# A change to a kernel

A Trainium2 kernel in raw Bass. Each change is traced through the code before it is run; then its result is given, and at the end why.

## The inputs

From the reference program:

~~~python
D_MODEL = 1024
BATCH = 1
SEQ = 512
DEPTH = 2
N_MIXERS = 2
EPS = 1e-6
M_HEADS = 8
M_QK_DIM = D_MODEL // (2 * M_HEADS)
M_V_DIM = D_MODEL // M_HEADS
M_CHUNK = 64
GATE_CAP = 15.0
M_IN = 2 * M_HEADS * M_QK_DIM + M_HEADS * M_V_DIM + D_MODEL + 2 * M_HEADS
A_HEAD_DIM = 64
A_Q_HEADS = D_MODEL // A_HEAD_DIM
A_KV_HEADS = 2
A_GROUP = A_Q_HEADS // A_KV_HEADS
WINDOW = 128
A_BLOCK = 128
A_IN = (A_Q_HEADS + 2 * A_KV_HEADS) * A_HEAD_DIM
D_FF = int(math.ceil(8 * D_MODEL / 3 / 128)) * 128
CONV_W = 3
N_MLSTM_LAYERS = (DEPTH + 1) // 2
N_ATTN_LAYERS = DEPTH // 2
kernel_name = "hybrid_mlstm_swa_sink_convffn"
_drawn_inputs = setup_inputs
def setup_inputs(seed: int = 0) -> dict:
    key = jax.random.key(seed)
    ks = jax.random.split(key, 24)
    nrm = lambda k, shape, s: jax.random.normal(k, shape, jnp.float32) * s
    LM, LA = N_MLSTM_LAYERS, N_ATTN_LAYERS
    f_bias = jnp.broadcast_to(jnp.linspace(3.0, 6.0, M_HEADS), (LM, M_HEADS)) + nrm(ks[2], (LM, M_HEADS), 0.1)
    i_bias = nrm(ks[3], (LM, M_HEADS), 0.1)
    gain = lambda k: 1.0 + nrm(k, (DEPTH, D_MODEL), 0.02)
    return {
        "x": nrm(ks[0], (BATCH, SEQ, D_MODEL), 1.0),
        "m_w_in": nrm(ks[1], (LM, D_MODEL, M_IN), D_MODEL ** -0.5),
        "m_gate_bias": jnp.stack([i_bias, f_bias], axis=1),
        "m_head_norm": 1.0 + nrm(ks[4], (LM, M_HEADS * M_V_DIM), 0.02),
        "m_w_out": nrm(ks[5], (LM, M_HEADS * M_V_DIM, D_MODEL), (M_HEADS * M_V_DIM) ** -0.5),
        "a_w_in": nrm(ks[6], (LA, D_MODEL, A_IN), D_MODEL ** -0.5),
        "a_b_in": nrm(ks[7], (LA, A_IN), 0.02),
        "a_sinks": nrm(ks[8], (LA, A_Q_HEADS), 0.5),
        "a_w_out": nrm(ks[9], (LA, A_Q_HEADS * A_HEAD_DIM, D_MODEL), (A_Q_HEADS * A_HEAD_DIM) ** -0.5),
        "a_b_out": nrm(ks[10], (LA, D_MODEL), 0.02),
        "norm_mix_pre": gain(ks[11]),
        "norm_mix_post": gain(ks[12]),
        "norm_ffn_pre": gain(ks[13]),
        "norm_ffn_post": gain(ks[14]),
        "f_w_up": nrm(ks[15], (DEPTH, D_MODEL, 2 * D_FF), D_MODEL ** -0.5),
        "f_conv_w": nrm(ks[16], (DEPTH, CONV_W, D_FF), CONV_W ** -0.5),
        "f_conv_b": nrm(ks[17], (DEPTH, D_FF), 0.02),
        "f_w_down": nrm(ks[18], (DEPTH, D_FF, D_MODEL), D_FF ** -0.5),
    }
def setup_inputs(seed=0):
    import zlib
    import numpy as np
    out = dict(_drawn_inputs(seed))
    spreads = {}
    factors = {'m_head_norm': 2.68, 'a_sinks': 7.666, 'norm_ffn_post': 3.2, 'f_conv_b': 3.316}
    for name, (base, spread) in spreads.items():
        noise = np.random.default_rng([zlib.crc32(name.encode()), seed]).standard_normal(out[name].shape)
        drawn = base * np.exp(spread * noise) if base else spread * noise
        out[name] = __import__('jax').numpy.asarray(drawn.astype(out[name].dtype))
    for name, factor in factors.items():
        out[name] = (out[name] * factor).astype(out[name].dtype)
    return out
~~~

## The kernel

This version passes the check below. Parts that the changes do not touch are left out, as marked.

~~~python
from contextlib import ExitStack
import concourse.bass as bass
from concourse import mybir
F32 = mybir.dt.float32
F32R = mybir.dt.float32r
BF16 = mybir.dt.bfloat16
ALU = mybir.AluOpType
ACT = mybir.ActivationFunctionType
P = 128
EPS = 1e-6
GATE_CAP = 15.0
MASKED = -1.0e30
# ... lines 13 to 15 left out
def trunk(nc, x, x_turned, columns, m_w_in, m_gate_bias, m_w_out, a_w_in, a_sinks, a_w_out,
          a_b_out, norm_mix_pre, norm_mix_post, norm_ffn_pre, norm_ffn_post, f_w_up, f_w_down, out):
    S, D = x.shape[1], x.shape[2]
    NB = S // P
    KT = D // P
    FF = f_w_down.shape[1]
    FT = FF // P
    MH = m_gate_bias.shape[2]
    DK, DV = D // (2 * MH), D // MH
    DH = 64
    QH = a_sinks.shape[1]
    KVH = (a_w_in.shape[2] // DH - QH) // 2
    HALF = 512
    ROWS = 2 * MH
    NS = 2 * NB
    HG = MH // 2
    AG = 4
    ASTEPS = QH // AG
    assert NB == 4 and KT == 8 and FT == 22 and MH == 8 and DV == P and DK == 64 and KVH == 2
    QK_UNITS, V_UNITS, O_UNITS = 2 * MH * DK // P, MH * DV * D // (P * D), D // P
# ... lines 36 to 38 left out
    G_V = 1 + QK_UNITS
    G_O = G_V + V_UNITS
    G_MOUT = G_O + O_UNITS
# ... lines 42 to 66 left out
        return counted(max(users, default=-1))
    def counted(g):
        return g + 1 + CREDIT
    with ExitStack() as ctx:
        def sb(name, shape, dt=F32):
            return ctx.enter_context(nc.sbuf_tensor(name, shape, dt))
        def sem(name):
            return ctx.enter_context(nc.semaphore(name))
        ps = ctx.enter_context(nc.psum_tensor("ps", [P, 8, HALF], F32))
# ... lines 76 to 83 left out
        arena = sb("arena", [P, 64 * 256 + 40])
        KB = 256
        ident = sb("ident", [P, P])
        causal = sb("causal", [P, P])
        ones = sb("ones", [P, 1])
# ... lines 89 to 94 stand in the diff
        VECS = 2 * 4 * FT + MH + A_UNITS
        vecs = sb("vecs", [P, VECS])
        g_col = sb("g_col", [P, KT])
        rs_col = sb("rs_col", [P, NB])
        u_all = [g[:].rearrange("p (h t) -> p h t", h=MH) for g in (g_post, g_pre)]
# ... lines 100 to 102 left out
        gate_b = sb("gate_b", [P, 2])
        hn_half = sb("hn_half", [P, MH])
        gt = sb("gt", [P, NB, 4, MH])
# ... lines 106 to 112 stand in the diff
        sink = sb("sink", [P, QH])
        asm = sb("asm", [P, 2, 6, AG])
        DV1 = DV + 1
        V = NB * MH * DV1
        v_tok = arena[:, 0:V].rearrange("p (c h v) -> p c h v", c=NB, h=MH)
        o_sig = arena[:, V:V + 16 * KB].rearrange("p (k t) -> p k t", k=KT)
        rows = arena[0:MH, V:V + 16 * KB].rearrange("p (r t) -> p r t", r=8)
        zrow = rows[:, 5]
        Q = V + 16 * KB
        qk_t = arena[:, Q:Q + 16 * KB].rearrange("p (k t) -> p k t", k=QK_UNITS)
        gated = arena[:, Q:Q + 4 * KB].rearrange("p (k t) -> p k t", k=KT)
# ... lines 124 to 133 stand in the diff
        va = arena[:, 20 * KB:22 * KB].rearrange("p (c f) -> p c f", c=NB)
        sc = arena[:, 22 * KB:30 * KB].rearrange("p (b j k) -> p b j k", b=2, j=AG)
        p_t = arena[:, 30 * KB:46 * KB].rearrange("p (b j k) -> p b j k", b=4, j=AG)
        b_out = arena[:, 60 * KB:64 * KB]
        hid = arena[:, 0:44 * KB].rearrange("p (f t) -> p f t", f=FT)
        cv = arena[:, 44 * KB:48 * KB].rearrange("p (b t) -> p b t", b=2)
        tmp = arena[:, 48 * KB:52 * KB]
        zn = arena[:, 52 * KB:60 * KB].rearrange("p (b f) -> p b f", b=2)
# ... lines 142 to 148 stand in the diff
        gate_sum = arena[0:40, Q + 7 * HALF:Q + 8 * HALF]
        hid_pair = [[w[:, 2, j * HALF:(j + 1) * HALF] for w in (w_hi, w_lo)] for j in range(2)]
        raw_in = [sem(f"raw_in{i}") for i in range(4)]
        w_hi_done, w_lo_done, w_used = sem("w_hi_done"), sem("w_lo_done"), sem("w_used")
        x_in = [sem(f"x_in{i}") for i in range(NB)]
        gain_in = sem("gain_in")
        vec_in, const_in, bout_in = sem("vec_in"), sem("const_in"), sem("bout_in")
        xt_in = [sem(f"xt_in{i}") for i in range(1 + KT // 2)]
        g_col_in, w_first_in, wg_in = sem("g_col_in"), sem("w_first_in"), sem("wg_in")
        first_hi, even_hi, even_lo = sem("first_hi"), sem("even_hi"), sem("even_lo")
        x_hi, x_lo, x_sq, sum_done = sem("x_hi"), sem("x_lo"), sem("x_sq"), sem("sum_done")
        ss_mm, rs_done, os_done, oh_mm = sem("ss_mm"), sem("rs_done"), sem("os_done"), sem("oh_mm")
        out_done = sem("out_done")
        half_sq, half_bias, yg_done = sem("half_sq"), sem("half_bias"), sem("yg_done")
        pool_done = sem("pool_done")
        act_chain, dve_chain = sem("act_chain"), sem("dve_chain")
        y_done, rs_post, rs_pre = sem("y_done"), sem("rs_post"), sem("rs_pre")
        yb_done, h_done = sem("yb_done"), sem("h_done")
        zn_done, zt_done, z_hi, z_lo = sem("zn_done"), sem("zt_done"), sem("z_hi"), sem("z_lo")
        cv0, cv1, cv2 = (sem(n) for n in ("cv0", "cv1", "cv2"))
        silu_done, hid_done = sem("silu_done"), sem("hid_done")
# ... lines 170 to 175 stand in the diff
        row_ready = sem("row_ready")
        row_act = sem("row_act")
        e_raw, e_exp, st_mm, w_done, n_mm, num_done, c_done, sq_done = (
            sem(n) for n in ("e_raw", "e_exp", "st_mm", "w_done", "n_mm", "num_done",
                             "c_done", "sq_done"))
        o_tanh, o_done = sem("o_tanh"), sem("o_done")
        fac_dve, fac_act = sem("fac_dve"), sem("fac_act")
        hs_done, ht_mm, gated_done, op_hi, op_lo = (
            sem(n) for n in ("hs_done", "ht_mm", "gated_done", "op_hi", "op_lo"))
        va_mm, va_done, s_mm, mx_done, p_done, pt_mm, pt_done, pv_mm, o_hi, o_lo = (
            sem(n) for n in ("va_mm", "va_done", "s_mm", "mx_done", "p_done", "pt_mm", "pt_done",
                             "pv_mm", "o_hi", "o_lo"))
        pn_done = sem("pn_done")
        qb_mm = sem("qb_mm")
        t_mm, t_hi, t_lo, inv_done = sem("t_mm"), sem("t_hi"), sem("t_lo"), sem("inv_done")
# ... lines 191 to 196 left out
        def products(n):
            last = [G_MOUT + KT, G_DOWN[0] + FT, G_AOUT + KT, G_DOWN[1] + FT][n // NB] - 1
            return (w_used, counted(last)) if n % NB == NB - 1 else (y_done, n - n // NB + 1)
# ... lines 200 to 209 left out
                    ("pre", NB - 1), ("turn", NB - 1, 0), ("turn", NB - 1, 1)]
        AT_STEPS = NB * ASTEPS
        WORK = [[w for w in block_work(s) if w[1] >= 0] for s in range(AT_STEPS + 1)]
# ... lines 213 to 221 stand in the diff
        def a_bank(n):
            return (0, 1, 2, 3, 2, 3, 5, 6, 7, 5)[n]
        def pair(s, j):
# ... lines 225 to 232 left out
        def _(sp):
# ... lines 234 to 237 left out
            def load_free(g):
                last = [q for q in range(g) if SLOT[q] % 4 == SLOT[g] % 4 and DMAS[q]]
                if last:
                    sp.wait_ge(w_lo_done, counted(last[-1]))
            def gains(post, pre):
                if post is not None:
                    nc.sync.dma_start(g_post[:], post.partition_broadcast(P)).then_inc(gain_in, 16)
                if pre is not None:
                    nc.sync.dma_start(g_pre[:], pre.partition_broadcast(P)).then_inc(gain_in, 16)
# ... lines 247 to 260 left out
            sp.wait_ge(pool_done, 1)
# ... lines 262 to 267 left out
            nc.sync.dma_start(sink[:], a_sinks[0].partition_broadcast(P)).then_inc(const_in, 16)
            nc.sync.dma_start(vecs[:], columns[:, KT:]).then_inc(vec_in, 16)
            for n in range(FIRST, QK_UNITS):
                g = g_qk(n)
# ... lines 272 to 279 stand in the diff
                load_free(G_V + n)
                load(G_V + n, w_k[:, 2 * kp:2 * kp + 2, VC + half * HALF:VC + (half + 1) * HALF],
                     raw[:, SLOT[G_V + n] % 4].rearrange("p (k c) -> p k c", k=2))
            OC = VC + MH * DV
            for n in range(O_UNITS):
                load_free(G_O + n)
                load(G_O + n, w_k[:, :, OC + n * P:OC + (n + 1) * P],
                     raw[:, SLOT[G_O + n] % 4].rearrange("p (k c) -> p k c", k=KT))
# ... lines 288 to 297 stand in the diff
                for j in range(4):
                    load_free(up + j)
                    tile = FT * (j % 2) + j // 2
                    load(up + j, w_up[:, :, tile * P:(tile + 1) * P],
                         raw[:, j].rearrange("p (k c) -> p k c", k=KT))
                with sp.Fori(1, FT // 2) as i:
                    for j in range(4):
                        sp.wait_ge(w_lo_done, i * 4 + counted(up + j - 4))
# ... lines 306 to 311 left out
                with sp.Fori(1, (FT - TAIL) // 2) as i:
                    for j in range(2):
                        sp.wait_ge(w_lo_done, i * 2 + counted(down + j - 2))
# ... lines 315 to 320 left out
            sp.wait_ge(zn_done, NB)
# ... lines 322 to 348 left out
            for b in range(NB):
                for half in range(2 if b == NB - 1 else 1):
                    hs = slice(half * HALF, (half + 1) * HALF) if b == NB - 1 else slice(0, D)
                    sp.wait_ge(h_done, 3 * NB + b + half + 1)
                    nc.sync.dma_start(out[0, b * P:(b + 1) * P, hs], h[:, b, hs]).then_inc(out_done, 16)
            sp.wait_ge(out_done, 16 * (NB + 1))
        @block.gpsimd
        def _(pool):
            nc.gpsimd.memset(ones[:], 1.0).then_inc(w_used, CREDIT)
# ... lines 358 to 374 left out
            nc.gpsimd.tensor_scalar(hn_half[:], head_norm, 0.5, None, ALU.mult).then_inc(pool_done, 1)
# ... lines 376 to 379 left out
            pool.wait_ge(row_ready, 2)
            nc.gpsimd.dma_start(u_dram.ap().rearrange("c h t -> h c t"),
                                u_rows[:].rearrange("h (c t) -> h c t", t=P)).then_inc(u_out, 16)
# ... lines 383 to 397 stand in the diff
                pool.wait_ge(w_lo_done, counted(G_AIN + n - 1))
                nc.gpsimd.tensor_tensor(w_lo[:, s], raw[:, s % 4], w_hi[:, s].bitcast(F32),
                                        ALU.subtract).then_inc(w_lo_done, 1)
            for s in range(AT_STEPS):
                b, lo = s % 2, P if s < ASTEPS else 0
                pool.wait_ge(inv_done, s + 1)
                nc.gpsimd.tensor_tensor(sc[:, b, :, lo:], sc[:, b, :, lo:],
                                        asm[:, b, 5].unsqueeze(2).to_broadcast([P, AG, 2 * P - lo]),
                                        ALU.mult).then_inc(pn_done, 1)
        @block.scalar
        def _(act):
            chain = [0]
            def link(ins):
                chain[0] += 1
                ins.then_inc(act_chain, 1)
                act.wait_ge(act_chain, chain[0])
            def split_hi(g):
                s = SLOT[g]
                act.wait_ge(raw_in[s % 4], landed(g))
                act.wait_ge(w_used, freed(g))
                nc.scalar.copy(w_hi[:, s], raw[:, s % 4]).then_inc(w_hi_done, 1)
# ... lines 419 to 423 left out
            def norm_post(n, b, bank, biased=False):
# ... lines 425 to 427 left out
                else:
                    act.wait_ge(*products(n))
# ... lines 430 to 448 left out
            for k in range(KT):
                m, cols = k // 2, slice(k % 2 * HALF, (k % 2 + 1) * HALF)
# ... lines 451 to 467 left out
            nc.scalar.activation(rs_row, rs_row, ACT.Exp, scale=-0.5).then_inc(rs_done, 1)
            link(nc.scalar.activation(rs_col[:], ps[:, 7, 0:NB], ACT.Ln, scale=1.0 / D, bias=eps_col[:, 0:1]))
            nc.scalar.activation(rs_col[:], rs_col[:], ACT.Exp, scale=-0.5).then_inc(rs_done, 1)
# ... lines 471 to 478 left out
            nc.scalar.activation(rows[:, 2], rows[:, 1], ACT.Ln, scale=1.0, bias=1.0)\
                .then_inc(row_act, 1)
            nc.scalar.preload_act_table_set(EXP_TANH_SET)
            act.wait_ge(row_ready, 2)
            for c in range(NB):
                cs = slice(c * P, (c + 1) * P)
                nc.scalar.activation(rows[:, 5, cs], rows[:, 4, cs], ACT.Exp,
                                     bias=u_rows[:, (c + 1) * P - 1:(c + 1) * P])
                nc.scalar.activation(rows[:, 6, cs], u_rows[:, cs], ACT.Exp,
                                     bias=decay[:, 0, c:c + 1])
            nc.scalar.activation(decay[:, 2], decay[:, 1], ACT.Exp)
# ... lines 490 to 499 stand in the diff
            for n in range(V_UNITS + 1):
                split_hi(G_V + n)
            act.wait_ge(gt_done, 1)
            def gated_hi(c, half):
                act.wait_ge(gated_done, 2 * c + half + 1)
                ks = slice(4 * half, 4 * half + 4)
                nc.scalar.copy(act_hi[:, ks, c * P:(c + 1) * P], gated[:, ks]).then_inc(op_hi, 1)
            def rms_heads(n, cols):
                act.wait_ge(fac_dve, n)
                link(nc.scalar.activation(fac[:, 1, cols], fac[:, 1, cols], ACT.Ln, scale=1.0 / DV,
# ... lines 510 to 544 stand in the diff
            for k in range(6, KT):
                split_hi(G_MOUT + k)
            for half in range(2):
# ... lines 548 to 566 left out
            def ffn(l):
                up, down = G_UP[l], G_DOWN[l]
                def hi_pair(i, t):
                    for q in range(2):
# ... lines 571 to 573 left out
                        act.wait_ge(w_used, i * 4 + counted(g - 4))
                        nc.scalar.copy(w_hi[:, 4 + s], raw[:, s]).then_inc(w_hi_done, 1)
                def conv(i, t):
                    f = i * 2 + t
                    act.wait_ge(w_used, i * 4 + counted(up + 2 * t))
                    nc.scalar.activation(cv[:, t], ps[:, 2 * t], ACT.Identity,
                                         scale=taps[l][:, 2, bass.ds(f, 1)],
# ... lines 581 to 650 left out
            def probs(s):
                b, blk = s % 2, s // ASTEPS
                lo = P if blk == 0 else 0
# ... lines 654 to 658 left out
            def turned(s):
                b, blk = s % 4, s // ASTEPS
                act.wait_ge(pt_mm, s + 1)
                lo = P if blk == 0 else 0
# ... lines 663 to 714 left out
        def _(dve):
            chain = [0]
            def link(ins):
                chain[0] += 1
                ins.then_inc(dve_chain, 1)
                dve.wait_ge(dve_chain, chain[0])
            def split_lo(g):
                s = SLOT[g]
                dve.wait_ge(w_hi_done, g + 1)
                nc.vector.tensor_tensor(w_lo[:, s], raw[:, s % 4], w_hi[:, s].bitcast(F32),
                                        ALU.subtract).then_inc(w_lo_done, 1)
# ... lines 726 to 761 left out
            for k in range(KT):
                m, cols = k // 2, slice(k % 2 * HALF, (k % 2 + 1) * HALF)
# ... lines 764 to 771 left out
                if k >= 1:
                    if k >= 2:
                        dve.wait_ge(sum_done, k - 1)
                    nc.vector.tensor_tensor(sq_sum, sq_sum, sq_new[:, k % 2], ALU.add).then_inc(sum_done, 1)
# ... lines 776 to 784 left out
            dve.wait_ge(w_used, counted(G_GATE))
            link(nc.vector.tensor_copy(gate_lo, ps[64:104, 5]))
            link(nc.vector.tensor_tensor(gate_sum, ps[0:40, 5], gate_lo, ALU.add))
            dve.wait_ge(rs_done, 1)
# ... lines 789 to 795 stand in the diff
            link(nc.vector.tensor_scalar(rows[:, 0], rows[:, 0], GATE_CAP, None, ALU.mult))
            link(nc.vector.tensor_scalar(rows[:, 1], rows[:, 2], -1.0, None, ALU.mult))
            link(nc.vector.tensor_tensor_scan(rows[:, 3], rows[:, 1], rows[:, 0], 0.0, ALU.add, ALU.max))
            for c in range(NB):
                cs = slice(c * P, (c + 1) * P)
# ... lines 801 to 814 left out
            dve.wait_ge(row_act, 2)
            dve.wait_ge(pool_done, 8)
            nc.vector.tensor_tensor(dsel[:], decay[:, 2].unsqueeze(1).to_broadcast([MH, MH, NB]),
                                    ident[0:MH, 0:MH].unsqueeze(2).to_broadcast([MH, MH, NB]),
                                    ALU.mult).then_inc(dsel_done, 1)
            dve.wait_ge(tr_mm, 1)
            link(nc.vector.tensor_copy(gt[:].rearrange("p c q h -> p (c q h)"), ps[:, 0, 0:NB * 4 * MH]))
# ... lines 822 to 831 stand in the diff
                                        ps[:, 4 + b].rearrange("p (h v) -> p h v", v=DV),
                                        rs_col[:, b:b + 1], None, ALU.mult).then_inc(v_done, 1)
            for n in range(2, V_UNITS):
# ... lines 835 to 848 left out
            dve.wait_ge(gt_done, 1)
            for b in range(NB):
                if b == 1:
                    split_lo(G_O)
                copy_v(1, b)
            def scale_o(s, ready, lo=0, hi=S):
# ... lines 855 to 908 stand in the diff
                link(nc.vector.reciprocal(fac[:, 0, cols], dm[:, c0:c1].rearrange("p c h -> p (c h)")))
                link(nc.vector.tensor_tensor(fac[:, 2, cols], fac[:, 0, cols], fac[:, 0, cols], ALU.mult))
                nc.vector.tensor_tensor(fac[:, 1, cols], fac[:, 2, cols],
                                        s2[:, c0:c1].rearrange("p c h -> p (c h)"),
                                        ALU.mult).then_inc(fac_dve, 1)
            def finish_factors(n, c0, c1):
                cols = slice(c0 * MH, c1 * MH)
                dve.wait_ge(fac_act, n)
                link(nc.vector.tensor_tensor(fac[:, 0, cols], fac[:, 0, cols], fac[:, 1, cols], ALU.mult))
            def scale_heads(c):
                hv = v_tok[:, c, :, 0:DV]
                f = fac[:, 0, c * MH:(c + 1) * MH].unsqueeze(2).to_broadcast([P, MH, DV])
                nc.vector.tensor_tensor(hv, hv, f, ALU.mult).then_inc(hs_done, 1)
            def gate_heads(c, half):
# ... lines 923 to 927 left out
                nc.vector.tensor_tensor(gated[:, ks], ps[:, 2 * (c % 2) + half]
                                        .rearrange("p (k t) -> p k t", t=P),
                                        o_sig[:, ks, c * P:(c + 1) * P], ALU.mult).then_inc(gated_done, 1)
            def gated_lo(c, half):
                dve.wait_ge(op_hi, 2 * c + half + 1)
                ks = slice(4 * half, 4 * half + 4)
                nc.vector.tensor_tensor(act_lo[:, ks, c * P:(c + 1) * P], gated[:, ks],
# ... lines 935 to 961 stand in the diff
            gate_heads(0, 1)
            scale_o(NS - 1, (w_used, counted(G_O + NS - 1)), S // 2, S)
            split_lo(G_MOUT + 3)
# ... lines 965 to 1001 left out
            def ffn(l):
# ... lines 1003 to 1029 left out
                def lo_hid(n):
                    dve.wait_ge(hid_hi, l * FT + n + 1)
                    j = n - (FT - TAIL)
                    hi, lo = (act_hi[:, j], act_lo[:, j]) if j >= 0 else hid_pair[n]
# ... lines 1034 to 1114 left out
            def masked_max(s):
                b, blk = s % 2, s // ASTEPS
                lo = P if blk == 0 else 0
# ... lines 1118 to 1120 left out
                for j in range(AG):
                    _, t, g = pair(s, j)
# ... lines 1123 to 1201 left out
        def _(pe):
# ... lines 1203 to 1221 left out
            def first_units(k):
                m, cols = k // 2, k % 2 * HALF
                pe.wait_ge(x_hi, k + 1)
                pe.wait_ge(*rounded(k))
                for n in range(FIRST):
                    cs = slice(cols + n * P, cols + (n + 1) * P)
                    nc.tensor.matmul(ps[:, n], w_hi[:, m, cs], act_hi[:, k], start=(k == 0), stop=False)
                pe.wait_ge(x_lo, k + 1)
                for n in range(FIRST):
                    cs = slice(cols + n * P, cols + (n + 1) * P)
                    nc.tensor.matmul(ps[:, n], w_hi[:, m, cs], act_lo[:, k], start=False, stop=False)
                pe.wait_ge(*((even_lo, m + 1) if k % 2 == 0 else (w_lo_done, counted(m))))
                for n in range(FIRST):
                    cs = slice(cols + n * P, cols + (n + 1) * P)
# ... lines 1236 to 1261 left out
            def v_unit(n):
# ... lines 1263 to 1283 left out
                ins.then_inc(w_used, 1)
            v_unit(0)
            pe.wait_ge(row_act, 2)
# ... lines 1287 to 1296 left out
            for n in range(2, V_UNITS):
                c = n - 2
                if c < NB:
                    if c >= 2:
                        pe.wait_ge(kw_done, c - 1)
                    else:
                        pe.wait_ge(pj_used, QK_UNITS)
                    for t in range(HG):
                        ins = nc.tensor.transpose(ps[:, 1 + c % 2, t * P:(t + 1) * P],
# ... lines 1306 to 1350 stand in the diff
                    ins = nc.tensor.transpose(ps[:, bank + k // 4, (k % 4) * P:(k % 4 + 1) * P],
                                              v_tok[:, c, k, 0:DV], ident[:])
                ins.then_inc(ht_mm, 1)
            pe.wait_ge(kw_done, NB)
            pe.wait_ge(gt_done, 1)
            keys(0)
            pe.wait_ge(v_done, 2 * NB)
            for s in range(NS):
                g = G_O + s
                pe.wait_ge(w_lo_done, counted(g))
                if s >= 2:
# ... lines 1362 to 1371 stand in the diff
                cs = slice(c * P, (c + 1) * P)
                for k in ks:
                    s = SLOT[g0 + k]
                    for half in range(2):
                        hs = slice(half * HALF, (half + 1) * HALF)
# ... lines 1377 to 1381 left out
                    if last:
                        ins.then_inc(w_used, 1)
                if not last and k == KT - 1:
                    ins.then_inc(y_done, 1)
            def out_block(c, bank, ks):
                for k in ks:
                    pe.wait_ge(op_lo, 2 * c + k // 4 + 1)
                    pe.wait_ge(w_lo_done, counted(G_MOUT + k))
                    out_part(c, bank, G_MOUT, [k], c == NB - 1)
            for c in range(NB):
# ... lines 1392 to 1395 left out
                bank = 4 + 2 * (c % 2)
# ... lines 1397 to 1403 left out
            def ffn(l, blocks_done, turn_last):
# ... lines 1405 to 1421 left out
                def down_part(s, pair, b, half, start, stop):
                    bs = slice(b * P, (b + 1) * P)
                    hs = slice(half * HALF, (half + 1) * HALF)
                    dst = ps[:, 2 * b + half]
                    hi, lo = pair
# ... lines 1427 to 1496 left out
            def scores(s):
# ... lines 1498 to 1501 left out
                lo = P if blk == 0 else 0
                for j in range(AG):
                    _, t, g = pair(s, j)
                    pr = slice(g * DH, (g + 1) * DH)
# ... lines 1506 to 1610 left out
def kernel(**inputs):
# ... lines 1612 to 1617 left out
    for name in _INS:
        a = np.ascontiguousarray(inputs[name])
        arrays[f"in_{name}"] = a
        args.append(nc.dram_tensor(f"in_{name}", a.shape, mybir.dt.from_np(a.dtype),
                                   kind="ExternalInput").ap())
# ... lines 1623 to 1627 left out
~~~

## The check

Each version is built for the chip and then run in the instruction-level simulator with its race detector on. The run must end, and the outputs must be finite and agree with the reference within bounds. A version can fail by a data race, a semaphore race, a deadlock, NaN or inf, wrong values, a read of memory that it has not written, or a refusal by the build. The simulator fills memory that was never written with NaN and refuses most reads of bytes that still belong to an earlier tile.

## Change 1, to the kernel above

~~~diff
--- before.py
+++ after.py
@@ -89,6 +89,7 @@
         band = sb("band", [P, 2 * P])
         u_rows = sb("u_rows", [MH, S])
         u_dram = nc.dram_tensor("u_dram", [NB, MH, P], F32, kind="Internal")
+        s_dram = nc.dram_tensor("s_dram", [MH, S], F32, kind="Internal")
         junk = sb("junk", [P, HG, P], BF16)
         stat = sb("stat", [P, 2, 4])
         eps_col = sb("eps_col", [P, 1])
@@ -106,7 +107,7 @@
         dm = sb("dm", [P, NB, MH])
         s2 = sb("s2", [P, NB, MH])
         fac = sb("fac", [P, 3, NB * MH])
-        dtmp = sb("dtmp", [P, HG])
+        dtmp = sb("dtmp", [P, MH])
         decay_own = sb("decay_own", [P, HG, NB])
         decay = sb("decay", [MH, 3, NB])
         dsel = sb("dsel", [MH, MH, NB])
@@ -124,10 +125,11 @@
         K = Q + 16 * KB
         kw = arena[:, K:K + 8 * KB].rearrange("p (c f) -> p c f", c=NB)
         E = K + 8 * KB
-        ew = arena[:, E:E + 4 * KB].rearrange("p (b t q) -> p b t q", b=2, t=HG)
+        ew = arena[:, E:E + 8 * KB].rearrange("p (b h q) -> p b h q", b=2, h=MH)
         I = E + 4 * KB
-        itmp = arena[:, I:I + HG * DV1].rearrange("p (t q) -> p t q", t=HG)
-        C = arena[:, I + HG * DV1:I + 2 * HG * DV1].rearrange("p (t q) -> p t q", t=HG)
+        h_flat = h[:].rearrange("p b f -> p (b f)")
+        s_all = h_flat[:, D:D + HG * 3 * P].rearrange("p (t q) -> p t q", t=HG)
+        C = h_flat[:, D + HG * 3 * P:D + HG * 3 * P + HG * DV1].rearrange("p (t q) -> p t q", t=HG)
         q_t = arena[:, 0:16 * KB].rearrange("p (k t) -> p k t", k=KT)
         k_t = arena[:, 16 * KB:18 * KB]
         v_t = arena[:, 18 * KB:20 * KB]
@@ -142,7 +144,7 @@
         wg = arena[:, I:I + 2 * 32 * KT].rearrange("p (k c) -> p k c", k=KT)
         wg_pack = w_hi[:, 7].rearrange("p (k c) -> p k c", k=KT)
         x_t = h[:].rearrange("p b (j t) -> p (b j) t", t=S)
-        rs_row = h[:, NB - 1, 0:S]
+        rs_row = h[:, NB - 1, S:]
         sq_sum = arena[:, K:K + S]
         sq_new = arena[:, K + S:K + 3 * S].rearrange("p (b t) -> p b t", b=2)
         gate_lo = arena[0:40, Q + 6 * HALF:Q + 7 * HALF]
@@ -170,6 +172,7 @@
         hid_hi, hid_lo = sem("hid_hi"), sem("hid_lo")
         pj_used = sem("pj_used")
         u_out, u_in = sem("u_out"), [sem(f"u_in{i}") for i in range(2)]
+        s_out, s_in, qs_done = sem("s_out"), sem("s_in"), sem("qs_done")
         tr_mm, gt_done, dsel_done, dec_mm, kt_mm, kw_done = (
             sem(n) for n in ("tr_mm", "gt_done", "dsel_done", "dec_mm", "kt_mm", "kw_done"))
         v_mm, v_done = sem("v_mm"), sem("v_done")
@@ -213,9 +216,9 @@
         TURNS = [w for ws in WORK for w in ws if w[0] == "turn"]
         def turn_bank(n):
             return 5 - (n % 2 if n >= len(TURNS) - 4 else 0)
-        def four(s):
-            return [(s % 2 * 2 + t, g, 4 * (s % 2) + 2 * t + g) for t in range(2) for g in range(2)]
-        INTRA, INTER = (2, 5), (3, 4)
+        PAIRS = [(t, g, 2 * t + g) for t in range(HG) for g in range(2)]
+        def out_at(t, g):
+            return 2 + 2 * (t // 2) + g, slice(t % 2 * DV1, (t % 2 + 1) * DV1)
         STATE = slice(2 * DV1, 3 * DV1)
         def qk_bank(n):
             return n if n < FIRST else (6, 7, 1, 2)[n - FIRST]
@@ -272,8 +275,7 @@
                 load_free(g)
                 load(g, w_k[:, :, n * P:(n + 1) * P], raw[:, SLOT[g] % 4].rearrange("p (k c) -> p k c", k=KT))
             sp.wait_ge(sum_done, KT - 1)
-            for b in range(NB - 1):
-                nc.sync.dma_start(h[:, b], x[0, b * P:(b + 1) * P]).then_inc(x_in[b], 16)
+            nc.sync.dma_start(h[:, 0], x[0, 0:P]).then_inc(x_in[0], 16)
             VC = 2 * MH * DK
             for n in range(V_UNITS):
                 half, kp = n // 4, n % 4
@@ -288,10 +290,11 @@
             for k in range(KT):
                 load_free(G_MOUT + k)
                 load(G_MOUT + k, m_w_out[0, k * P:(k + 1) * P])
-            sp.wait_ge(e_raw, NS)
+            sp.wait_ge(e_raw, NB)
             gains(norm_mix_post[0], norm_ffn_pre[0])
             sp.wait_ge(os_done, O_UNITS + 1)
-            nc.sync.dma_start(h[:, NB - 1], x[0, (NB - 1) * P:]).then_inc(x_in[NB - 1], 16)
+            for b in range(1, NB):
+                nc.sync.dma_start(h[:, b], x[0, b * P:(b + 1) * P]).then_inc(x_in[b], 16)
             def ffn_loads(l):
                 up, down = G_UP[l], G_DOWN[l]
                 w_up = f_w_up[l].rearrange("(k p) n -> p k n", p=P)
@@ -383,15 +386,29 @@
             pool.wait_ge(u_out, 16)
             for c in range(2):
                 u_everywhere(c)
+            pool.wait_ge(row_act, 2)
+            nc.gpsimd.dma_start(s_dram.ap(), rows[:, 6]).then_inc(s_out, 16)
+            pool.wait_ge(s_out, 16)
+            for g in range(2):
+                nc.gpsimd.dma_start(s_all[g * DK:(g + 1) * DK], s_dram.ap()
+                                    .rearrange("(t g) q -> g t q", g=2)[g][:, P:].partition_broadcast(DK))\
+                    .then_inc(s_in, 16)
+            pool.wait_ge(s_in, 32)
             for n in range(O_UNITS):
                 if n in (2, 4):
-                    pool.wait_ge(e_raw, n)
+                    pool.wait_ge(e_raw, n // 2)
                     u_everywhere(n // 2 + 1)
                 for half in range(2 if n == O_UNITS - 1 else 1):
                     ts = slice(half * S // 2, (half + 1) * S // 2) if n == O_UNITS - 1 else slice(0, S)
                     pool.wait_ge(o_tanh, n + half + 1)
                     nc.gpsimd.tensor_scalar(o_sig[:, n, ts], o_sig[:, n, ts], hn_half[:, n:n + 1],
                                             hn_half[:, n:n + 1], ALU.mult, ALU.add).then_inc(o_done, 1)
+                if n in (1, 3, 5):
+                    c = n // 2 + 1
+                    pool.wait_ge(st_mm, c + 1)
+                    q_c = qk_t[:, 0:HG, c * P:(c + 1) * P]
+                    nc.gpsimd.tensor_tensor(q_c, q_c, s_all[:, :, (c - 1) * P:c * P], ALU.mult)\
+                        .then_inc(qs_done, 1)
             for n in range(2, 4):
                 s = SLOT[G_AIN + n]
                 pool.wait_ge(w_hi_done, G_AIN + n + 1)
@@ -490,10 +507,10 @@
             nc.scalar.activation(rows[:, 7], rows[:, 3], ACT.Exp, scale=-1.0).then_inc(row_act, 1)
             def squares(s):
                 c = s // 2
-                act.wait_ge(num_done, s + 1)
+                act.wait_ge(num_done, s // 2 + 1)
                 if s >= 1:
                     act.wait_ge(sq_done, s)
-                for n, (_, _, hd) in enumerate(four(s)):
+                for n, hd in enumerate(range(4 * (s % 2), 4 * (s % 2) + 4)):
                     ins = nc.scalar.activation(junk[:, n], v_tok[:, c, hd, 0:DV],
                                                ACT.Square, accum_out=s2[:, c, hd:hd + 1])
                 ins.then_inc(sq_done, 1)
@@ -510,35 +527,42 @@
                                           bias=eps_col[:, 0:1]))
                 nc.scalar.activation(fac[:, 1, cols], fac[:, 1, cols], ACT.Exp, scale=-0.5)\
                     .then_inc(fac_act, 1)
-            for s in range(NS):
-                act.wait_ge(e_raw, s + 1)
-                nc.scalar.activation(ew[:, s % 2], ew[:, s % 2], ACT.Exp).then_inc(e_exp, 1)
-                if s < NS - 1:
-                    split_hi(G_O + s + 1)
-                if s == NS - 2:
+            def exponents(c):
+                act.wait_ge(e_raw, c + 1)
+                nc.scalar.activation(ew[:, c % 2], ew[:, c % 2], ACT.Exp).then_inc(e_exp, 1)
+            def tanh_o(n, count, lo=0, hi=S):
+                act.wait_ge(os_done, count)
+                nc.scalar.activation(o_sig[:, n, lo:hi], o_sig[:, n, lo:hi], ACT.Tanh, scale=0.5)\
+                    .then_inc(o_tanh, 1)
+            exponents(0)
+            for c in range(NB):
+                split_hi(G_O + 2 * c + 1)
+                if c >= 1:
+                    squares(2 * c - 2)
+                tanh_o(2 * c, 2 * c + 1)
+                if c < NB - 1:
+                    exponents(c + 1)
+                    split_hi(G_O + 2 * c + 2)
+                else:
                     for k in range(2):
                         split_hi(G_MOUT + k)
-                if s == NS - 1:
-                    for k in range(2, 4):
-                        split_hi(G_MOUT + k)
-                    squares(s - 1)
-                    act.wait_ge(os_done, s + 1)
-                    nc.scalar.activation(o_sig[:, s, 0:S // 2], o_sig[:, s, 0:S // 2], ACT.Tanh, scale=0.5)\
-                        .then_inc(o_tanh, 1)
-                    gated_hi(0, 0)
-                if s == NS - 3:
+                if c >= 1:
+                    squares(2 * c - 1)
+                if c < NB - 1:
+                    tanh_o(2 * c + 1, 2 * c + 2)
+                if c == NB - 2:
                     nc.scalar.preload_act_table_set(LN_EXP_SET)
                     rms_heads(1, slice(0, 2 * MH))
                     nc.scalar.preload_act_table_set(EXP_TANH_SET)
-                lo = S // 2 if s == NS - 1 else 0
-                act.wait_ge(os_done, s + (2 if lo else 1))
-                nc.scalar.activation(o_sig[:, s, lo:], o_sig[:, s, lo:], ACT.Tanh, scale=0.5)\
-                    .then_inc(o_tanh, 1)
-                if 1 <= s < NS - 1:
-                    squares(s - 1)
+            tanh_o(NS - 1, NS, 0, S // 2)
+            for k in range(2, 4):
+                split_hi(G_MOUT + k)
+            gated_hi(0, 0)
+            tanh_o(NS - 1, NS + 1, S // 2, S)
             nc.scalar.preload_act_table_set(LN_EXP_SET)
             split_hi(G_MOUT + 4)
             gated_hi(0, 1)
+            squares(NS - 2)
             squares(NS - 1)
             split_hi(G_MOUT + 5)
             rms_heads(2, slice(2 * MH, NB * MH))
@@ -789,7 +813,12 @@
             nc.vector.tensor_tensor(gate_sum, gate_sum, rs_row[0:40], ALU.mult).then_inc(row_ready, 1)
             def copy_qk(n):
                 dve.wait_ge(w_used, counted(g_qk(max(n, FIRST - 1))))
-                nc.vector.tensor_tensor(qk_t[:, n], ps[:, qk_bank(n)], rs_row, ALU.mult).then_inc(pj_used, 1)
+                if n < HG:
+                    ins = nc.vector.scalar_tensor_tensor(qk_t[:, n], ps[:, qk_bank(n)], DK ** -0.5, rs_row,
+                                                         ALU.mult, ALU.mult)
+                else:
+                    ins = nc.vector.tensor_tensor(qk_t[:, n], ps[:, qk_bank(n)], rs_row, ALU.mult)
+                ins.then_inc(pj_used, 1)
             for n in range(FIRST):
                 copy_qk(n)
             dve.wait_ge(row_act, 1)
@@ -822,10 +851,9 @@
             dve.wait_ge(dec_mm, 1)
             for g in range(2):
                 pr = slice(g * DK, (g + 1) * DK)
-                nc.vector.tensor_copy(decay_own[pr], ps[pr, 3, 0:MH * NB]
-                                      .rearrange("p (t g c) -> p t g c", g=2, c=NB)[:, :, g])
-            nc.vector.tensor_scalar(gt[:, :, 2], gt[:, :, 2], DK ** -0.5, None, ALU.mult)\
-                .then_inc(gt_done, 1)
+                ins = nc.vector.tensor_copy(decay_own[pr], ps[pr, 3, 0:MH * NB]
+                                            .rearrange("p (t g c) -> p t g c", g=2, c=NB)[:, :, g])
+            ins.then_inc(gt_done, 1)
             def copy_v(half, b):
                 dve.wait_ge(*values(half, b))
                 nc.vector.tensor_scalar(v_tok[:, b, 4 * half:4 * half + 4, 0:DV],
@@ -855,54 +883,41 @@
                 dve.wait_ge(*ready)
                 nc.vector.tensor_tensor(o_sig[:, s, lo:hi], ps[:, 6 + s % 2, lo:hi], rs_row[:, lo:hi],
                                         ALU.mult).then_inc(os_done, 1)
-            def weights(s):
-                c = s // 2
+            def weights(c):
                 dve.wait_ge(u_in[c % 2], 16 * (c // 2 + 1))
-                for t, g, hd in four(s):
+                for t, g, hd in PAIRS:
                     ins = nc.vector.scalar_tensor_tensor(
-                        ew[:, s % 2, 2 * g + t % 2], u_all[c % 2][:, hd], gt[:, c, 0, hd:hd + 1],
+                        ew[:, c % 2, HG * g + t], u_all[c % 2][:, hd], gt[:, c, 0, hd:hd + 1],
                         causal[:], ALU.add, ALU.min)
                 ins.then_inc(e_raw, 1)
-            def weigh(s):
-                dve.wait_ge(e_exp, s + 1)
-                dve.wait_ge(st_mm, s + 1)
-                e = ew[:, s % 2].rearrange("p (g t) q -> p g (t q)", g=2)
-                nc.vector.scalar_tensor_tensor(e, ps[:, 0:2, 0:2 * P], DK ** -0.5, e, ALU.mult,
-                                               ALU.mult).then_inc(w_done, 1)
-            def state(s):
-                c, own = s // 2, slice(2 * (s % 2), 2 * (s % 2) + 2)
+            def weigh(c):
+                dve.wait_ge(e_exp, c + 1)
+                dve.wait_ge(st_mm, c + 1)
+                e = ew[:, c % 2].rearrange("p (g t) q -> p g (t q)", g=2)
+                nc.vector.tensor_tensor(e, ps[:, 0:2], e, ALU.mult).then_inc(w_done, 1)
+            def state(c):
                 if c == NB - 1:
                     return
-                dve.wait_ge(n_mm, s + 1)
-                new = ps[:, INTRA[0]:INTRA[1] + 1:INTRA[1] - INTRA[0], STATE]
+                dve.wait_ge(n_mm, c + 1)
+                new = ps[:, 2:2 + HG, STATE]
                 if c == 0:
-                    ins = nc.vector.tensor_copy(C[:, own], new)
+                    ins = nc.vector.tensor_copy(C, new)
                 else:
-                    dec = decay_own[:, own, c].unsqueeze(2).to_broadcast([P, 2, DV1])
-                    link(nc.vector.tensor_tensor(C[:, own], C[:, own], dec, ALU.mult))
-                    ins = nc.vector.tensor_tensor(C[:, own], C[:, own], new, ALU.add)
+                    dec = decay_own[:, :, c].unsqueeze(2).to_broadcast([P, HG, DV1])
+                    link(nc.vector.tensor_tensor(C, C, dec, ALU.mult))
+                    ins = nc.vector.tensor_tensor(C, C, new, ALU.add)
                 ins.then_inc(c_done, 1)
-            def outputs(s):
-                c, hs = s // 2, slice(4 * (s % 2), 4 * (s % 2) + 4)
-                def products(banks):
-                    return ps[:, banks[0]:banks[1] + 1:banks[1] - banks[0], 0:2 * DV1]\
-                        .rearrange("p g (t v) -> p g t v", v=DV1)
-                dve.wait_ge(n_mm, s + 1)
-                out = v_tok[:, c, hs].rearrange("p (t g) v -> p g t v", g=2)
-                scaled = itmp[:].rearrange("p (g t) v -> p g t v", g=2)
-                if c > 0:
-                    s_inter = gt[:, c, 2, hs].rearrange("p (t g) -> p g t", g=2)
-                    link(nc.vector.tensor_tensor(scaled, products(INTER),
-                                                 s_inter.unsqueeze(3).to_broadcast([P, 2, 2, DV1]),
-                                                 ALU.mult))
-                    ins = nc.vector.tensor_tensor(out, products(INTRA), scaled, ALU.add)
-                else:
-                    ins = nc.vector.tensor_copy(out, products(INTRA))
+            def outputs(c):
+                dve.wait_ge(n_mm, c + 1)
+                for a in range(2):
+                    ins = nc.vector.tensor_copy(
+                        v_tok[:, c, 4 * a:4 * a + 4].rearrange("p (b g) v -> p g b v", g=2),
+                        ps[:, 2 + 2 * a:4 + 2 * a, 0:2 * DV1].rearrange("p g (b v) -> p g b v", v=DV1))
                 ins.then_inc(num_done, 1)
-                dve.wait_ge(num_done, s + 1)
-                den = v_tok[:, c, hs, DV]
+                dve.wait_ge(num_done, c + 1)
+                den = v_tok[:, c, :, DV]
                 link(nc.vector.scalar_tensor_tensor(dtmp[:], den, -1.0, den, ALU.mult, ALU.max))
-                link(nc.vector.tensor_tensor(dm[:, c, hs], dtmp[:], gt[:, c, 3, hs], ALU.max))
+                link(nc.vector.tensor_tensor(dm[:, c], dtmp[:], gt[:, c, 3], ALU.max))
             def head_factors(c0, c1):
                 cols = slice(c0 * MH, c1 * MH)
                 dve.wait_ge(sq_done, 2 * c1)
@@ -935,27 +950,28 @@
                                         act_hi[:, ks, c * P:(c + 1) * P].bitcast(F32), ALU.subtract)\
                     .then_inc(op_lo, 1)
             weights(0)
-            for s in range(NS):
-                if s >= 1:
-                    outputs(s - 1)
-                    state(s - 1)
-                weigh(s)
-                if s + 1 < NS:
-                    weights(s + 1)
-                    split_lo(G_O + s + 1)
-                if s == NS - 2:
-                    for k in range(2):
-                        split_lo(G_MOUT + k)
-                if s == NS - 3:
+            for c in range(NB):
+                if c >= 1:
+                    outputs(c - 1)
+                    state(c - 1)
+                weigh(c)
+                split_lo(G_O + 2 * c + 1)
+                if c < NB - 1:
+                    weights(c + 1)
+                else:
+                    finish_factors(1, 0, 2)
+                    scale_heads(0)
+                scale_o(2 * c, (w_used, counted(G_O + 2 * c)))
+                if c < NB - 1:
+                    split_lo(G_O + 2 * c + 2)
+                    scale_o(2 * c + 1, (w_used, counted(G_O + 2 * c + 1)))
+                if c == NB - 2:
                     head_factors(0, 2)
-                if s < NS - 1:
-                    scale_o(s, (w_used, counted(G_O + s)))
-                else:
-                    scale_o(s, (oh_mm, 1), 0, S // 2)
-            finish_factors(1, 0, 2)
-            scale_heads(0)
+            split_lo(G_MOUT)
+            scale_o(NS - 1, (oh_mm, 1), 0, S // 2)
+            split_lo(G_MOUT + 1)
             split_lo(G_MOUT + 2)
-            outputs(NS - 1)
+            outputs(NB - 1)
             gate_heads(0, 0)
             scale_heads(1)
             gated_lo(0, 0)
@@ -1306,45 +1322,43 @@
                                                   qk_t[:, HG + t, c * P:(c + 1) * P], ident[:])
                     ins.then_inc(kt_mm, 1)
                 v_unit(n)
-            def keys(s):
-                cs = slice(s // 2 * P, (s // 2 + 1) * P)
-                if s >= 1:
-                    pe.wait_ge(w_done, s)
-                for t, g, hd in four(s):
+            def keys(c):
+                cs = slice(c * P, (c + 1) * P)
+                if c >= 1:
+                    pe.wait_ge(w_done, c)
+                for t, g, hd in PAIRS:
                     pr = slice(g * DK, (g + 1) * DK)
-                    ins = nc.tensor.matmul(ps[:, g, (t % 2) * P:(t % 2 + 1) * P], qk_t[pr, HG + t, cs],
-                                           qk_t[pr, t, cs], start=True, stop=True)
+                    ins = nc.tensor.matmul(ps[:, g, t * P:(t + 1) * P], qk_t[pr, HG + t, cs], qk_t[pr, t, cs],
+                                           start=True, stop=True)
                 ins.then_inc(st_mm, 1)
-            def combine(s):
-                c = s // 2
+            def combine(c):
                 cs = slice(c * P, (c + 1) * P)
-                if s >= 1:
-                    pe.wait_ge(num_done, s)
-                    k = min(s, NS - 2)
-                    pe.wait_ge(c_done, k)
                 if c > 0:
-                    for t, g, hd in four(s):
+                    pe.wait_ge(num_done, c)
+                    pe.wait_ge(c_done, c)
+                    pe.wait_ge(qs_done, c)
+                    for t, g, hd in PAIRS:
                         pr = slice(g * DK, (g + 1) * DK)
-                        nc.tensor.matmul(ps[:, INTER[g], (t % 2) * DV1:(t % 2 + 1) * DV1],
-                                         qk_t[pr, t, cs], C[pr, t], start=True, stop=True)
-                if s < NS - 1:
-                    keys(s + 1)
+                        bank, cols = out_at(t, g)
+                        nc.tensor.matmul(ps[:, bank, cols], qk_t[pr, t, cs], C[pr, t], start=(t % 2 == 0),
+                                         stop=False)
                 if c < NB - 1:
-                    for t, g, hd in four(s):
+                    keys(c + 1)
+                    for t, g, hd in PAIRS:
                         pr = slice(g * DK, (g + 1) * DK)
-                        nc.tensor.matmul(ps[pr, INTRA[t % 2], STATE], kw[:, c, hd * DK:(hd + 1) * DK],
-                                         v_tok[:, c, hd], start=True, stop=True)
-                pe.wait_ge(w_done, s + 1)
-                for t, g, hd in four(s):
-                    ins = nc.tensor.matmul(ps[:, INTRA[g], (t % 2) * DV1:(t % 2 + 1) * DV1],
-                                           ew[:, s % 2, 2 * g + t % 2], v_tok[:, c, hd],
-                                           start=True, stop=True)
+                        nc.tensor.matmul(ps[pr, 2 + t, STATE], kw[:, c, hd * DK:(hd + 1) * DK],
+                                         v_tok[:, c, hd], start=(c == 0), stop=False)
+                pe.wait_ge(w_done, c + 1)
+                for t, g, hd in PAIRS:
+                    bank, cols = out_at(t, g)
+                    ins = nc.tensor.matmul(ps[:, bank, cols], ew[:, c % 2, HG * g + t], v_tok[:, c, hd],
+                                           start=False, stop=(t % 2 == 1))
                 ins.then_inc(n_mm, 1)
             def turn_heads(c):
                 bank = 2 * (c % 2)
                 pe.wait_ge(hs_done, c + 1)
                 if c == 1:
-                    pe.wait_ge(num_done, NS)
+                    pe.wait_ge(num_done, NB)
                 if c >= 2:
                     pe.wait_ge(gated_done, 2 * (c - 1))
                 for k in range(KT):
@@ -1362,10 +1376,11 @@
                     pe.wait_ge(os_done, s - 1)
                 if s < NS - 1:
                     project(SLOT[g], 6 + s % 2).then_inc(w_used, 1)
-                    combine(s)
+                    if s % 2:
+                        combine(s // 2)
                 else:
                     project(SLOT[g], 6 + s % 2, 0, S // 2).then_inc(oh_mm, 1)
-                    combine(s)
+                    combine(NB - 1)
                     turn_heads(0)
                     project(SLOT[g], 6 + s % 2, S // 2, S).then_inc(w_used, 1)
             def out_part(c, bank, g0, ks, last):
~~~

### Trace

1. The diff, hunk by hunk.
- New `s_dram` [8, 512]; `dtmp` grows to 8 columns.
- `ew` doubles to 8*KB; `itmp` goes; `s_all` and `C` move into `h`.
- `rs_row` moves to `h[:, 3, 512:]`.
- New semaphores `s_out`, `s_in`, `qs_done`.
- `PAIRS` and `out_at` replace `four`, `INTRA`, `INTER`: banks 2 to 5.
- SP: only `h[:, 0]` loads early; blocks 1 to 3 load after `os_done` 9; `e_raw` wait becomes 4.
- Pool: `rows[:, 6]` to `s_dram`, back into `s_all`; q scaled in place; `e_raw` waits halved.
- ACT: `squares`, `exponents`, `tanh_o` rescheduled by chunk.
- DVE: q scaled in `copy_qk`; `gt_done` moves to the last `decay_own` copy; `weights`, `weigh`, `state`, `outputs` work on whole chunks; new loop.
- PE: `keys` and `combine` per chunk with new start flags; `num_done` wait becomes 4.

2. Space. V = 4128, Q = 8224, K = 12320, E = 14368, I = 15392. New `ew` spans 14368 to 16416, inside the arena's 16424. It covers `wg` (15392 to 15904). Is `wg` still live when `ew[:, 1]` is written? DVE passes `dve.wait_ge(w_used, counted(G_GATE))` long before `weights(1)`, so the gate product is done. In `h_flat`, `s_all` is 1024 to 2560, `C` 2560 to 3076, `rs_row` 3584 to 4096; `C` would have touched the old `rs_row` at 3072, and the move clears it. The writers of `rs_row` are left out.

3. `rows[:, 6]` against `o_sig`. `rows = arena[0:MH, V:V + 16 * KB]` with r=8 and `o_sig = arena[:, V:V + 16 * KB]` with k=8 share bytes: `rows[:, 6]` is `o_sig[0:8, 6]`. The new DMA reads it after `pool.wait_ge(row_act, 2)`. `scale_o(6)` overwrites it in DVE trip c=3. Is that ordered? `scale_o(6)` follows `outputs(2)`, which waits `n_mm` 3; `combine(2)` waits `qs_done` 2; Pool raises that after `pool.wait_ge(s_out, 16)`. That chain closes it.

4. `s_all` writes against `x_t`. Pool is past `row_ready` 2, which DVE raises after `copy_qk(0..FIRST-1)` waited on `w_used` and after all `x_lo` work, so the `x_t` readers are behind it. `s_in` is waited only at the full 32, and `s_out` at 16. The Trainium skill page "DMA: Bandwidth & Descriptors" warns against partial counts on a shared semaphore; none is taken here. The source after rearrange is [4, 384], broadcast to 64 partitions, matching `s_all[g*64:(g+1)*64]`. Source repetition is allowed and the last dimension is contiguous.

5. Late loads into `h[:, 1:4]` after `os_done` 9. They overwrite `s_all`, `C`, `rs_row`. The ninth `os_done` is the final `scale_o(NS - 1, ..., S // 2, S)`, after `outputs(3)` waited `n_mm` 4. `combine(3)` read `C` before that and waited `qs_done` 3, covering the last `s_all` read. The last `C` write is covered by `c_done` 3 in `combine(3)`. Ordered.

6. In-place q scaling. At n=1,3,5, c=1,2,3, Pool waits `st_mm` c+1. `keys(0)` gives 1, `keys(1)` inside `combine(0)` gives 2, so `keys(c)` has finished reading q chunk c. The inter products wait `qs_done` c. SBUF-only operands, legal on GpSimd. Head index 2t+g matches `(t g)`; the factor 0.125 now sits in q for both paths, and both old factors are removed.

7. Deadlock walk. PE: project 0, project 1, `combine(0)`: `keys(1)` waits `w_done` 1. DVE `weigh(0)` needs `e_exp` 1 and `st_mm` 1. But project 1 waits `w_lo_done` for G_O+1, and `split_lo(G_O+1)` follows `weigh(0)`; ACT does `exponents(0)`, then `split_hi(G_O+1)`. No cycle. `combine(1)` needs `qs_done` 1: Pool needs `o_tanh` 2, which is `tanh_o(1, 2)` after `os_done` 2, `scale_o(1)` in DVE trip 0, needing project 1 only. `weights(2)` needs `u_everywhere(2)` at Pool n=2, after `e_raw` 1 and q scale 1 (`st_mm` 2). `combine(2)` needs Pool n=3: `o_tanh` 4, `os_done` 4, project 3, issued before `combine(1)`. `combine(3)` needs `o_tanh` 6, which precedes `rms_heads(1)` on ACT; `fac_dve` 1 comes from `head_factors(0, 2)` after `sq_done` 4, given by `squares(3)` before `tanh_o(5)`. DVE trip 3 `finish_factors` then passes. `split_lo(G_O+7)` follows `weigh(3)`, needing `keys(3)` in `combine(2)`, issued before project 7. The chain runs through.

8. `ew` reuse. `weights(2)` overwrites `ew[:, 0]`, read by intra products of `combine(0)`; `outputs(0)` waited `n_mm` 1 earlier on DVE. `keys(c)` overwrites banks 0 and 1 after `w_done` c.

9. PSUM readers. `outputs(c)` and `state(c)` read banks 2 to 5 after `n_mm` c+1; the next `combine` waits `num_done` c+1 and `c_done` c+1. In `combine(0)` the first writes to banks 2 to 5 follow `kw_done` 4, `gt_done` 1 and `v_done` 8. Does `gt_done` on the second `decay_own` copy cover the first copy out of bank 3 and the `gt` copy? The `gt` copy is linked; the first copy precedes on DVE's in-order queue, and `v_done` 8 adds later DVE completions.

10. Start flags, c>0. `out_at`: t=0,1 to banks 2,3; t=2,3 to banks 4,5. Even t has `start=True`, clearing the whole bank on all four quadrants, as the Trainium skill page "PSUM — Partial Sum Buffer" states; odd t finds clear bits and overwrites. State products into `ps[pr, 2+t, 258:387]` with `start=False` find clear bits in banks 2 to 5 and overwrite. Intra products add onto columns 0:258. Right.

11. Start flags, c=0. State products with `start=True`: g=0 clears quadrants 0 and 1 of bank 2+t, g=1 quadrants 2 and 3. All four banks are cleared on all quadrants before the intra products, which overwrite columns 0:258. The state products themselves carry no `stop=True`; the intra products that follow in the same banks do, and the same page says the last flag has no effect on the bits.

12. Row tiles. Inter products and `keys` with g=0 use rows 0:64, g=1 rows 64:128, and land in banks 2/4 against 3/5, and 0 against 1: separate banks. State products use all 128 rows and follow row-tile writes to the same bank at other columns, with eight `keys` matmuls between; matmuls finish in program order.

13. `outputs` layout. Head 4a+2b+g comes from bank 2+2a+g, slot b, equal to t=2a+b. It overwrites `v_tok[:, c]` after `n_mm`. `num_done` sits on the second copy, and DVE waits on it before reading `den`. `squares(s)` waits `num_done` s//2+1; `sq_done` totals 8. `turn_heads(0)` writes banks 0,1 after `w_done` 4 in `combine(3)`; `turn_heads(1)` waits `num_done` 4. `gains` waits `e_raw` 4, the last `u_all` read.

14. Weighing. No certain fault appears. The riskiest new access is the DMA refill of `h[:, 1:4]` over `C` and `s_all`, closed by `sp.wait_ge(os_done, O_UNITS + 1)` through `outputs(NB - 1)`; next are the accumulations onto the inter products, whose bits `start=(t % 2 == 0)` clears first. The forecast is a pass.

Verdict before the run: it passes the check (chance of passing: 66 in 100).

### Result

The version failed with a data race.

~~~text
PsumBankConflict: PSUM bank conflict (core 0): PE WRITE(ps) and the earlier DVE READ(ps) both use PSUM bank 7, partitions 0-31, and nothing orders them: the earlier instruction is DVE instruction #156 and engine PE is only synchronized with DVE instructions through #153.
Prior Instruction I-1807 : DVE TensorTensor wait:S[oh_mm]>=1 out=[dt.float32@arena_set+7712:[[16424, 128], [1, 256]]] in=[dt.float32@ps_set+3584:[[4096, 128], [1, 256]], dt.float32@h_set+3584:[[4096, 128], [1, 256]]] op=AluOpType.mult  update:S[os_done]++1
Current Instruction I-3524 :  PE Matmult out=[dt.float32@ps_set+3840:[[4096, 128], [1, 256]]] in=[dt.float32r@act_hi_set+256:[[4096, 128], [1, 256]], dt.float32r@w_hi_set+3072:[[8192, 128], [1, 128]]] start_tensor_calc=True stop_tensor_calc=False tile_size=(128, 128) tile_position=(0, 0) 
~~~

## Trying a fix

PE writes `ps` columns 256 to 511 of bank 7, the second half of `project` for `s == NS - 1`, while DVE #156, `scale_o(NS - 1, (oh_mm, 1), 0, S // 2)`, may still read columns 0 to 255. Different columns of one bank and quadrant conflict. The only late DVE wait before that write is `hs_done` 1 in `turn_heads(0)`. Before the change `scale_heads(0)` followed this read, so the wait covered it. The change moved `scale_heads(0)` ahead: it is #153, then `scale_o(6)`, `split_lo(G_MOUT)` and the read make #154 to #156. The repair must order the read before the write. The read raises `os_done` to 8 after seven full calls, so PE should wait for `NS`. Moving `scale_heads(0)` back would undo the schedule. Earlier projections already wait for `os_done` `s - 1`.

~~~diff
--- before.py
+++ after.py
@@ -1383,4 +1383,5 @@
                     combine(NB - 1)
                     turn_heads(0)
+                    pe.wait_ge(os_done, NS)
                     project(SLOT[g], 6 + s % 2, S // 2, S).then_inc(w_used, 1)
             def out_part(c, bank, g0, ks, last):
~~~

The eighth `os_done` comes from the very read that conflicts, and the ninth needs the second half of the projection, so the count is exact. No cycle arises: DVE reaches that read after `oh_mm` 1, which PE raises before `combine(NB - 1)`, and `split_lo(G_MOUT)` needs only an earlier ACT split. The remaining risk is a later fault that this one hid, in the refill of `h` or in left-out lines that depended on the old order. Chance of passing: 82 in 100.

The patched version passed the check.

The run bears out the cause and the count of eight; the patched version was not run on a chip. The wait cures the fault: PE cannot start the second half before the conflicting read has completed. PE is held there until the read, and the DVE instructions queued ahead of it, have completed. "Earlier projections already wait" holds for `s >= 2` only. Moving `finish_factors(1, 0, 2)` and `scale_heads(0)` back below the read would also mend it, at the cost of that part of the change.

## Why change 1 failed

The rule comes from the Trainium skill page "PSUM — Partial Sum Buffer": two engines on one bank and quadrant collide even at disjoint columns, the reader mostly gets wrong data and an error is raised. A chip would be harmed whenever the two overlap (not run). What protected these lines before the change was `pe.wait_ge(hs_done, c + 1)` in `turn_heads(0)`, only because its increment stood behind the read in DVE order.

The trace in hindsight. No step visited banks 6 and 7. Step 9, "PSUM readers", covers banks 2 to 5 and the `gt` copy out of bank 0 only. Step 13 reached the spot, "`turn_heads(0)` writes banks 0,1 after `w_done` 4", but did not follow its `hs_done` wait on to the `project` behind it. Step 7 noted "DVE trip 3 `finish_factors` then passes" and tested the move only for deadlock. The trace took the unchanged PE tail to have kept its ordering. Listing PE's waits between the two halves of bank 7 would have shown none raised after the first half's read. Step 14's "No certain fault appears" was therefore false. Two smaller statements were also false, without bearing on this fault. Step 2 says that the writers of `rs_row` are left out, but the in-place `nc.scalar.activation(rs_row, rs_row, ACT.Exp, scale=-0.5)` is printed. Step 7 says that `scale_o(1)` needs project 1 only, but `split_lo(G_O + 2)` stands ahead of it on DVE and needs the ACT split that follows `exponents(1)`. Step 12's eight `keys` matmuls are a gap, not a wait, so its claim about the state products rests on program order alone, while its separate banks for the g=0 and g=1 row tiles hold; the passing simulator run of the patched version does not settle the state products for the chip.

To carry over. When a change reorders one engine's instructions, list for each moved semaphore increment every access that its waiter was implicitly ordered behind. Do this above all where two halves of one PSUM bank are written by PE and read by DVE in turn.
